# A change to a kernel

A Trainium2 kernel in raw Bass. Each change is traced through the code before it is run; then its result is given, and at the end why.

## The inputs

From the reference program:

~~~python
D_MODEL = 1024
BATCH = 1
SEQ = 256
DEPTH = 1
CHUNK = 64
CONV_CH = D_MODEL // 2
CONV_WIDTH = 31
RET_HEADS = 8
RET_DV = (D_MODEL // 2) // RET_HEADS
RET_DK = RET_DV // 2
D_MIX = CONV_CH + RET_HEADS * RET_DV
N_MEM = 256
XATTN_HEADS = 4
XATTN_HEAD_DIM = D_MODEL // XATTN_HEADS
D_FF = 4 * D_MODEL
ROPE_BASE = 10000.0
EPS = 1e-6
IN_SPLITS = (CONV_CH, CONV_CH, RET_HEADS * RET_DK, RET_HEADS * RET_DK, RET_HEADS * RET_DV, RET_HEADS * RET_DV)
D_IN = sum(IN_SPLITS)
BRANCH_WIDTH = D_MODEL // 2
N_BRANCHES = 3
SB_HEADS = 8
SB_HEAD_DIM = BRANCH_WIDTH // SB_HEADS
SB_BLOCK = 128
SGU_LEN = 128
SGU_GROUPS = 4
SGU_GROUP_DIM = BRANCH_WIDTH // SGU_GROUPS
CONV_WIDTH_2 = 3
MEM_TOKENS = 256
XA_HEADS = 4
XA_HEAD_DIM = D_MODEL // XA_HEADS
FFN_HIDDEN = ((8 * D_MODEL // 3 + 255) // 256) * 256
W_QKV = 3 * BRANCH_WIDTH
W_SGU = 2 * BRANCH_WIDTH
W_CONV = 3 * BRANCH_WIDTH
W_GATES = N_BRANCHES * D_MODEL
IN_COLS = W_QKV + W_SGU + W_CONV + W_GATES
def setup_inputs(seed=0):
    out = dict(first_inputs(seed))
    for name, value in second_inputs(seed + 1).items():
        if name != "x":
            out[name + "_2"] = value
    return out
def setup_inputs(seed=0):
    import zlib
    import numpy as np
    out = dict(_drawn_inputs(seed))
    spreads = {}
    factors = {'conv_ln_w': 4.416,
     'conv_ln_b': 5.527,
     'ret_gn_w': 5.472,
     'norm_xattn_w': 8.0,
     'norm_mem_w': 8.0,
     'norm_mix_g_2': 2.737,
     'sgu_ln_g_2': 8.0,
     'sgu_ln_b_2': 8.0,
     'b_spatial_2': 8.0,
     'norm_xa_g_2': 8.0,
     'mem_norm_g_2': 8.0,
     'norm_ffn_g_2': 14.987,
     'final_g_2': 8.046,
     'norm_mlp_w': 3.385}
    for name, (base, spread) in spreads.items():
        noise = np.random.default_rng([zlib.crc32(name.encode()), seed]).standard_normal(out[name].shape)
        drawn = base * np.exp(spread * noise) if base else spread * noise
        out[name] = __import__('jax').numpy.asarray(drawn.astype(out[name].dtype))
    for name, factor in factors.items():
        out[name] = (out[name] * factor).astype(out[name].dtype)
    return out
~~~

## The kernel

This version passes the check below. Parts that the changes do not touch are left out, as marked.

~~~python
from contextlib import ExitStack
import numpy as np
import concourse.bass as bass
from concourse import mybir
F32 = mybir.dt.float32
F32R = mybir.dt.float32r
I32 = mybir.dt.int32
ACT = mybir.ActivationFunctionType
ALU = mybir.AluOpType
AX_X = mybir.AxisListType.X
P = 128
D = 1024
S = 256
TB = S // P
KD = D // P
HALF = D // 2
# ... lines 17 to 22 left out
RET_HEADS, RET_DK, RET_DV, CHUNK = 8, 32, 64, 64
ROPE_HALF = RET_DK // 2
XA_HEADS = 4
XA_SCALE = float(D // XA_HEADS) ** -0.5
D_FF = 4 * D
# ... lines 28 to 37 left out
FAR = 1.0e9
# ... lines 39 to 47 left out
I_OUT1 = 18
I_Q1, I_O1 = 22, 26
# ... lines 50 to 58 left out
R_MIX, R_XA, R_MLP, R_MIX2, R_XA2, R_FF2 = range(6)
# ... lines 60 to 64 left out
Q_MIX, Q_MEM, Q_XA, Q_MLP, Q_F, Q_MIX2, Q_MEM2, Q_XA2, Q_FF2, Q_FINAL = range(10)
def slab_places():
    place, uses, before, last, count = [], [], [], {}, {}
# ... lines 68 to 105 left out
def build(nc, a, out):
    with ExitStack() as ctx:
        arena = ctx.enter_context(nc.sbuf_tensor("arena", [P, ARENA_WORDS], F32))
        cursor = [0]
        def at(name, shape, off, dt=F32):
            assert off + int(np.prod(shape[1:])) <= ARENA_WORDS, (name, off)
            return nc.alloc_sbuf_tensor_at(name, shape, dt, offset=ARENA + 4 * off)
        def new(name, shape, dt=F32):
            t = at(name, shape, cursor[0], dt)
            cursor[0] += -(-int(np.prod(shape[1:])) // 8) * 8
# ... lines 116 to 119 left out
        h = new("h", [P, TB, D])
        xh = new("xh", [P, KD, S], F32R)
        xl = new("xl", [P, KD, S], F32R)
        xn0 = cursor[0]
        xn = new("xn", [P, TB, D])
        gain = new("gain", [P, D])
# ... lines 126 to 135 left out
        ln_g = new("ln_g", [P, HALF])
        ln_b = new("ln_b", [P, HALF])
        b_sp = new("b_sp", [P, SGU_GROUPS, P])
        ws_t = new("ws_t", [P, SGU_GROUPS, P])
        kv0 = cursor[0]
        kT = new("kT", [P, KD, NMEM])
        vm = new("vm", [P, 2, D])
        split0 = cursor[0]
        mem_h = new("mem_h", [P, KD, NMEM], F32R)
        mem_l = new("mem_l", [P, KD, NMEM], F32R)
        t0 = cursor[0]
        k_at, v_at = [(split0, split0 + 2 * D), (kv0, split0)], [(kv0, kv0 + 2 * D), (kv0 + 2 * D, split0 + 2 * D)]
        k_split = [[at(f"k{b + 1}_{part}", [P, KD, NMEM], off, F32R) for part, off in zip("hl", k_at[b])] for b in range(2)]
        v_split = [[at(f"v{b + 1}_{part}", [P, 2, D], off, F32R) for part, off in zip("hl", v_at[b])] for b in range(2)]
        u_pad = new("u_pad", [P, 4, CONV_W - 1 + S])
        c_acc = new("c_acc", [P, 4, S])
        c_tap = at("c_tap", [P, S], xn0)
        c_rest = at("c_rest", [P, S], xn0 + S)
        c_prod = at("c_prod", [P, TAP_BATCH, S], xn0 + 2 * S)
        rgs = new("rgs", [P, 4, S])
        mt0 = cursor[0]
        qkT = new("qkT", [P, 4, S])
        rv = new("rv", [P, TB, HALF])
        mem_tok = at("mem_tok", [P, 2, D], mt0)
        m1 = cursor[0]
        sig1 = at("sig1", [P, 2, S], m1)
        dist_i = at("dist_i", [P, S], kv0 + 2 * D, I32)
        rope_t = at("rope_t", [P, 4, 256], m1)
        dec = at("dec", [P, RET_HEADS, S], kv0)
        s_dec = at("s_dec", [P, 2, RET_COLS], m1 + 2 * S)
        n_v, n_y, n_t = (at(f"n_{x}", [P, S], m1 + S * i) for i, x in enumerate("vyt"))
        cursor[0] = m1 + 2 * S + 2 * RET_COLS
        dist = new("dist", [P, S])
        ang = new("ang", [P, 2, TB, ROPE_HALF])
        sincos = new("sincos", [P, 2, TB, ROPE_HALF])
        turns = new("turns", [P, TB, ROPE_HALF])
        pos_i = new("pos_i", [P, TB], I32)
        pos_f = new("pos_f", [P, TB])
        freq = new("freq", [P, ROPE_HALF])
        qk = at("qk", [P, TB, HALF], kv0 + 2 * D)
        ry = at("ry", [P, TB, HALF], kv0 + 2 * D)
        qkr = at("qkr", [P, TB, HALF], kv0 + 3 * D)
        ry_sq = at("ry_sq", [P, TB, HALF], kv0 + 3 * D)
        retT = at("retT", [P, 4, S], kv0 + 3 * D)
        c_sq = at("c_sq", [P, 4, S], t0)
        c_out = at("c_out", [P, 4, S], t0)
        rows_a = at("rows_a", [ROWS_A, P], kv0)
        rows_b = at("rows_b", [CONV_W * 4, P], kv0 + P)
        ws_rows = at("ws_rows", [P, SGU_GROUPS, P], kv0 + 2 * P)
        rows_g = at("rows_g", [KD * len(GAIN_COLS), P], kv0 + 6 * P)
        cursor[0] = t0
        q_h, q_l = new("q_h", [P, KD, S], F32R), new("q_l", [P, KD, S], F32R)
        prob = new("prob", [P, 2 * TB, NMEM])
        probT_h, probT_l = new("probT_h", [P, 2, 2, S], F32R), new("probT_l", [P, 2, 2, S], F32R)
        cursor[0] = t0
        ff_r = new("ff_r", [P, 2, 2 * S])
        ff_u = new("ff_u", [P, 2, 2 * S])
        hg_sq = at("hg_sq", [P, TB, D], t0)
        ff_h = at("ff_h", [P, 4, S], split0, F32R)
        ff_l = at("ff_l", [P, 4, S], split0 + D, F32R)
        cursor[0] = t0
        mem2_tok = at("mem2_tok", [P, 2, D], t0)
        qkT2 = new("qkT2", [P, 8, S])
        sb0 = cursor[0]
        mem2_h = at("mem2_h", [P, KD, NMEM], sb0, F32R)
        mem2_l = at("mem2_l", [P, KD, NMEM], sb0 + 2 * D, F32R)
        mem2_sq = at("mem2_sq", [P, 2, D], sb0)
# ... lines 203 to 208 left out
        y3_pad = at("y3_pad", [P, 4, CONV3 - 1 + S], kv0)
        cc_s = at("cc_s", [P, 2, S], kv0 + 4 * (CONV3 - 1 + S))
        acc3 = at("acc3", [P, 4, S], kv0 + 4 * (CONV3 - 1 + S) + 2 * S)
        merged = at("merged", [P, KD, S], kv0)
        vg = at("vg", [P, TB, HALF], kv0 + 3 * D)
        sig2 = at("sig2", [P, 4, S], kv0 + 3 * D)
        y_h = [at("ya_h", [P, 4, S], xn0, F32R), at("yb_h", [P, 4, S], split0, F32R),
               at("yc_h", [P, 4, S], split0 + 2 * D, F32R)]
        y_l = [at("ya_l", [P, 4, S], xn0 + D, F32R), at("yb_l", [P, 4, S], split0 + D, F32R),
               at("yc_l", [P, 4, S], split0 + 3 * D, F32R)]
# ... lines 219 to 226 left out
        r_mix, r_mem, r_xa, r_mlp, r_f, r_mix2, r_ff2 = (cols(2) for _ in range(7))
# ... lines 228 to 250 left out
        fill, const_ready, dist_ready, dist_set, freq_ready = sem("fill"), sem("const_ready"), sem("dist_ready"), sem("dist_set"), sem("freq_ready")
# ... lines 252 to 271 left out
        xo_ready, xo_hi, xo_lo = sem("xo_ready"), sem("xo_hi"), sem("xo_lo")
# ... lines 273 to 283 left out
        UPD = {I_OUT1: 0, I_O1: 1, I_FF1: 2, I_OUT2: 3, I_O2: 4, I_FF2: 5}
        @block.sync
        def _(sp):
# ... lines 287 to 294 left out
            def rows_b_form(w, row, col=0, n=D, nk=2):
# ... lines 296 to 325 left out
            for j in range(4):
                load(I_V1 + j, rows_b_form(a["xkv_w"], 256 * j, D))
            for j, k in enumerate(OUT1_ORDER):
                load(I_OUT1 + j, rows_b_form(a["w_out"], 256 * k))
            for j in range(4):
                load(I_Q1 + j, panel_a(a["xq_w"], 256 * j))
# ... lines 332 to 352 left out
            for n, br in enumerate(BRANCH_ORDER):
                for half in range(2):
                    i = I_BR + 6 * n + 3 * half
                    for j in range(2):
                        load(i + j, panel_a(w2, 8 * HALF + D * br + HALF * half + 256 * j))
# ... lines 358 to 391 left out
        def _(pool):
# ... lines 393 to 404 left out
            pool.iota(dist_i[:, :], pattern=[[1, S]], base=0, channel_multiplier=-1).then_inc(dist_ready, 1)
# ... lines 406 to 421 left out
            pool.memset(ws_t[CHUNK:P, :, 0:CHUNK], 0.0).then_inc(ws_masked, 1)
# ... lines 423 to 458 left out
        def _(pe):
# ... lines 460 to 484 left out
            def form_b_rows(i, k0, xt, tbs, first, last, step=0, n=D):
# ... lines 486 to 488 left out
                for kk in range(nk):
                    for tb in tbs:
                        t = slice(tb * P, (tb + 1) * P)
                        for half in range(n // HALF):
                            c = slice(half * HALF, (half + 1) * HALF)
                            mm = mm3(tok(2 * tb + half) if n == D else None, (xt[0][:, k0 + kk, t], xt[1][:, k0 + kk, t]),
                                     (wh[:, kk, c], wl[:, kk, c]), first and kk == 0, last and kk == nk - 1)
                return mm
            def form_b(i0, xt, order, ready, between, midway=None):
                for j in range(2):
                    ready(order[j])
                    form_b_rows(i0 + j, 2 * order[j], xt, (0, 1), j == 0, False).then_inc(slab_used, 1)
                if midway:
                    midway()
                for j in (2, 3):
                    ready(order[j])
                    mm = form_b_rows(i0 + j, 2 * order[j], xt, (0,), False, j == 3)
                mm.then_inc(tb0_done, 1)
                for j in (2, 3):
                    form_b_rows(i0 + j, 2 * order[j], xt, (1,), False, j == 3).then_inc(slab_used, 1)
                    if j == 2:
                        between()
# ... lines 511 to 530 left out
            def raw_transpose(n, tb, upd=None):
                for m, (bank, k0, k1) in enumerate(raw_pieces(n, tb)):
                    if upd is not None:
                        pe.wait_ge(h_updated, 6 * upd + 2 * tb + m + 1)
# ... lines 535 to 548 left out
            def x_attention(b, i_q, i_o, ready, between):
# ... lines 550 to 558 left out
                            mm = mm3(tok(u % 4)[:, 0:NMEM], [q[:, f, tb * P:(tb + 1) * P] for q in (q_h, q_l)],
                                     [k[:, f, :] for k in k_split[b]], kk == 0, kk == 1)
                        mm.then_inc(xs_ready, 1)
                def turn(hd):
                    for tb in range(TB):
                        u = TB * hd + tb
                        pe.wait_ge(xp_ready, 8 * b + u + 1)
                        for m in range(2):
                            mm = pe.transpose(feat(hd)[:, m * S + tb * P:m * S + (tb + 1) * P],
                                              prob[:, u % 4, m * P:(m + 1) * P], ident[:, :])
                    mm.then_inc(xp_t, 1)
                def values(hd):
                    pe.wait_ge(xpT_ready, 4 * b + hd + 1)
                    pe.wait_ge(*v_done[b])
                    for kk in range(2):
                        f = 2 * hd + kk
                        for m in range(2):
                            mm = mm3(feat(hd)[:, kk * S:(kk + 1) * S], [v[:, m, f * P:(f + 1) * P] for v in v_split[b]],
                                     [p[:, hd % 2, m, :] for p in (probT_h, probT_l)], m == 0, m == 1)
                    mm.then_inc(xo_ready, 1)
                form_a(i_q, (0,), (xh, xl), ready=ready)
                form_a(i_q + 1, (1,), (xh, xl))
                pe.wait_ge(*((v_ready, 4), (v2_lo, 4))[b])
# ... lines 582 to 600 stand in the diff
            pe.transpose(feat(3)[:, 0:KD], rows_g[0:KD, :], ident[0:KD, 0:KD]).then_inc(gains_t, 1)
            for tb in range(TB):
                pe.wait_ge(x_loaded[tb], 16)
                raw_transpose(R_MIX, tb)
            form_a(0, (0,), x_t, ready=raw_ready(R_MIX))
            form_a(1, (1,), x_t)
            spread(0, tok(0))
            form_a(2, (2,), x_t)
            pe.wait_ge(row_ready, 1)
            norm_transpose(N_MEM, mem_tok)
            pe.wait_ge(gains_ready, 1)
            form_a(3, (3,), x_t)
            pe.wait_ge(rows_loaded, 16 * (len(ROW_OF) + 2 + len(GAIN_COLS) - 1))
            normed(N_MEM)
            pe.transpose(tok(2)[:, 0:ROWS_A], rows_a[:, :], ident[0:ROWS_A, 0:ROWS_A])
            pe.transpose(tok(2)[:, P:P + 4 * CONV_W], rows_b[:, :], ident[0:4 * CONV_W, 0:4 * CONV_W])
            n = KD * len(GAIN_COLS)
            pe.transpose(tok(2)[:, 2 * P:2 * P + n], rows_g[:, :], ident[0:n, 0:n])
            for g in range(SGU_GROUPS):
                mm = pe.transpose(tok(3)[:, g * P:(g + 1) * P], ws_rows[:, g, :], ident[:, :])
            mm.then_inc(rows_t, 1)
            form_b_half(I_QK, 0, x_t)
            pe.wait_ge(cols_ready, 4)
# ... lines 624 to 689 left out
            form_b_rows(I_OUT1, 2 * OUT1_ORDER[0], x_t, (0,), True, False)
# ... lines 691 to 695 left out
            form_b_rows(I_OUT1, 2 * OUT1_ORDER[0], x_t, (1,), True, False).then_inc(slab_used, 1)
            form_b_rows(I_OUT1 + 1, 2 * OUT1_ORDER[1], x_t, (0, 1), False, False).then_inc(slab_used, 1)
            pe.wait_ge(conv_lo, 1)
            for j in (2, 3):
                mm = form_b_rows(I_OUT1 + j, 2 * OUT1_ORDER[j], x_t, (0,), False, j == 3)
            mm.then_inc(tb0_done, 1)
            pe.wait_ge(conv_lo, 2)
            for j in (2, 3):
                form_b_rows(I_OUT1 + j, 2 * OUT1_ORDER[j], x_t, (1,), False, j == 3).then_inc(slab_used, 1)
                if j == 2:
                    raw_transpose(R_XA, 0, UPD[I_OUT1])
            raw_transpose(R_XA, 1, UPD[I_OUT1])
            pe.wait_ge(k_ready, 4)
            x_attention(0, I_Q1, I_O1, raw_ready(R_XA), lambda: raw_transpose(R_MLP, 0, UPD[I_O1]))
            raw_transpose(R_MLP, 1, UPD[I_O1])
            def mlp1(g, first=False, last=False):
                step = 0 if first else 4 * g
                i = I_FF1
                for c in range(2):
                    if first:
                        pe.wait_ge(xo_lo, 4)
# ... lines 717 to 721 left out
                if last:
# ... lines 723 to 726 left out
                    for c in range(2):
                        form_b_rows(i + 2 + c, 2 * c, u_t, (1,), False, c == 1, step=step).then_inc(slab_used, 1)
                        if c == 0:
                            raw_transpose(R_MIX2, 0, UPD[I_FF1])
# ... lines 731 to 738 left out
            raw_transpose(R_MIX2, 1, UPD[I_FF1])
# ... lines 740 to 835 left out
            form_b(I_OUT2, x_t, range(4), lambda s: pe.wait_ge(merged_lo, 1 + s // 2),
                   lambda: raw_transpose(R_XA2, 0, UPD[I_OUT2]), second_memory)
# ... lines 838 to 840 left out
            raw_transpose(R_XA2, 1, UPD[I_OUT2])
# ... lines 842 to 848 left out
            x_attention(1, I_Q2, I_O2, None, lambda: raw_transpose(R_FF2, 0, UPD[I_O2]))
            raw_transpose(R_FF2, 1, UPD[I_O2])
# ... lines 851 to 860 left out
            pe.wait_ge(xo_lo, 8)
# ... lines 862 to 880 left out
        def _(act):
            count = [0]
            def after(ins):
                count[0] += 1
                ins.then_inc(act_step, 1)
                act.wait_ge(act_step, count[0])
            def hi(i, step=0, turn=0):
                s = PLACE[i]
                act.wait_ge(w_loaded[s], 16 * (USES[i] + 1) + 16 * turn)
                if BEFORE[i] is not None:
                    act.wait_ge(slab_used, BEFORE[i] + 1 + step)
                act.activation(w_hi[:, s, :], w_ring[:, s, :], ACT.Copy).then_inc(hi_done, 1)
            def norm_square(src, tb, use, junk=None):
                if use + tb > 0:
                    act.wait_ge(norm_sq, 2 * use + tb)
                act.activation(xn[:, tb, :] if junk is None else junk, src[:, tb, :], ACT.Square,
                               accum_out=sq_sum[:, 2 * use + tb:2 * use + tb + 1]).then_inc(norm_sq, 1)
# ... lines 898 to 902 left out
            def raw_split_hi(n, tb, which=range(4)):
                for m, (bank, k0, k1) in enumerate(raw_pieces(n, tb)):
# ... lines 905 to 907 left out
                    for k in range(k0, k1):
                        act.activation(xh[:, k, tb * P:(tb + 1) * P], tok(bank)[:, (k - k0) * P:(k - k0 + 1) * P], ACT.Copy,
# ... lines 910 to 915 left out
            def boundary(n, use, nxt):
                hi(nxt)
                hi(nxt + 1)
                raw_split_hi(n, 0)
                raw_split_hi(n, 1)
                hi(nxt + 2)
                for tb in range(TB):
                    norm_square(h, tb, use)
                hi(nxt + 3)
# ... lines 925 to 986 left out
            act.wait_ge(dist_set, 1)
            act.wait_ge(cols_ready, 4)
            for hd in range(RET_HEADS):
                act.activation(dec[:, hd, :], dist[:, :], ACT.Exp, scale=float(LOG_G[hd])).then_inc(dec_ready, 1)
# ... lines 991 to 1004 left out
            def values(i):
                used_slab(i + 3)
                for m in range(2):
                    for half in range(2):
                        v = vm if i == I_V1 else v_split[1][0]
                        act.activation(v[:, m, half * HALF:(half + 1) * HALF], tok(2 * m + half), ACT.Copy).then_inc(v_ready, 1)
# ... lines 1011 to 1026 left out
            tap_products(9)
            tap_products(10)
            act.wait_ge(ret_ready, 1)
            used_slab(I_RG + 1)
            act.activation(xh[:, 4:8, :], retT[:, :, :], ACT.Copy).then_inc(ret_hi, 1)
            hi(20)
            act.wait_ge(ret_lo, 1)
            values(I_V1)
            def conv_square(tb):
                t = slice(tb * P, (tb + 1) * P)
                act.wait_ge(conv_centred, tb + 1)
                act.activation(c_sq[:, :, t], c_acc[:, :, t], ACT.Square).then_inc(conv_squared, 1)
            hi(21)
            conv_square(0)
            conv_square(1)
            act.wait_ge(k_ready, 4)
            act.activation(k_split[0][0][:, :, :], kT[:, :, :], ACT.Copy).then_inc(k1_hi, 1)
            for tb in range(TB):
                t = slice(tb * P, (tb + 1) * P)
                act.wait_ge(conv_normed, tb + 1)
                for c in range(4):
                    ins = act.activation(c_out[:, c, t], c_acc[:, c, t], ACT.Silu, bias=cols_a[:, ROW_OF["conv_ln_b"] + c:ROW_OF["conv_ln_b"] + c + 1],
                                         scale=cols_a[:, ROW_OF["conv_ln_w"] + c:ROW_OF["conv_ln_w"] + c + 1])
# ... lines 1050 to 1059 stand in the diff
                    act.activation(q_h[:, 2 * j:2 * j + 2, :], blocks(feat(j)), ACT.Copy).then_inc(xq_hi, 1)
                    if j < 3:
                        hi(i_o + j)
                def exps(hd):
                    for u in range(TB * hd, TB * hd + TB):
                        act.wait_ge(xmax_ready, 8 * b + u + 1)
                        act.activation(prob[:, u % 4, :], tok(u % 4)[:, 0:NMEM], ACT.Exp, bias=xneg[:, u:u + 1], scale=r_xa[:, u % TB:u % TB + 1],
                                       accum_out=xsum[:, u:u + 1]).then_inc(xexp_ready, 1)
                def p_t(hd):
                    act.wait_ge(xp_t, 4 * b + hd + 1)
                    if hd >= 2:
                        act.wait_ge(xo_ready, 4 * b + hd - 1)
                    act.activation(probT_h[:, hd % 2, :, :], blocks(feat(hd)), ACT.Copy).then_inc(xp_hi, 1)
                def out_hi(hd):
                    act.wait_ge(xo_ready, 4 * b + hd + 1)
                    act.activation(xh[:, 2 * hd:2 * hd + 2, :], blocks(feat(hd)), ACT.Copy).then_inc(xo_hi, 1)
                q(0)
# ... lines 1077 to 1092 stand in the diff
            x_attention(0, I_Q1, I_O1)
            boundary(R_MLP, Q_MLP, I_FF1)
            def mlp1(g, first=False, splits=True):
                step = 0 if first else 4 * g
                two = 0 if first else 2 * g
                for c in range(2):
                    act.wait_ge(slab_used, I_FF1 + c + 1 + step)
                    if not first:
                        act.wait_ge(ff_lo, two - 1 + c)
                    act.activation(ff_r[:, c, :], feat(c), ACT.Relu).then_inc(relu_ready, 1)
                    act.wait_ge(relu_ready, two + c + 1)
                    act.activation(ff_h[:, 2 * c:2 * c + 2, :], blocks(ff_r[:, c, :]), ACT.Square).then_inc(ff_hi, 1)
                    if splits:
                        hi(I_FF1 + 4 + c, step, 0 if first else g)
                if splits:
                    for c in range(2, 4):
                        hi(I_FF1 + 4 + c, step, 0 if first else g)
            mlp1(0, first=True)
            with act.Fori(1, G1 - 1) as g:
                mlp1(g)
            mlp1(G1 - 1, splits=False)
            hi(I_SBQK)
            hi(I_SBQK + 1)
# ... lines 1116 to 1191 left out
            def merged_split(half):
                act.wait_ge(merge_done, 5 + half)
                act.activation(xh[:, 4 * half:4 * half + 4, :], merged[:, 4 * half:4 * half + 4, :], ACT.Copy).then_inc(merged_hi, 1)
# ... lines 1195 to 1244 left out
            for j in range(4):
                hi(I_V2 + 4 + j)
                if j == 3:
                    values(I_V2)
            x_attention(1, I_Q2, I_O2)
            boundary(R_FF2, Q_FF2, I_FF2)
            row_copy(2, tok(0))
            def glu(g, i, first=False, last=False, step=0, turn=0):
                nxt = ff2_gate(1) if first else i + 3
                if last:
                    hi(N_SLABS - 1)
                elif not first:
                    hi(nxt, step, turn)
# ... lines 1258 to 1261 left out
                if not first and not last:
                    hi(nxt + 1, step, turn)
# ... lines 1264 to 1266 left out
                if not last:
                    hi(nxt + 2, step, turn)
# ... lines 1269 to 1271 left out
            with act.Fori(0, G2 - 4) as t:
                glu(t + 3, ff2_gate(3), step=3 * t, turn=t)
            glu(G2 - 1, ff2_gate(G2 - 1), last=True)
            for tb in range(TB):
                for half in range(2):
                    act.wait_ge(h_updated, 6 * UPD[I_FF2] + 2 * tb + half + 1)
# ... lines 1278 to 1282 left out
        def _(dve):
            count = [0]
            def after(ins):
                count[0] += 1
                ins.then_inc(dve_step, 1)
                dve.wait_ge(dve_step, count[0])
            def lo(i, step=0):
                s = PLACE[i]
                dve.wait_ge(hi_done, i + 1 + step)
                dve.tensor_tensor(w_lo[:, s, :], w_ring[:, s, :], w_hi[:, s, :].bitcast(F32), ALU.subtract).then_inc(lo_done, 1)
            def rsqrt(v, y, t):
                after(dve.tensor_scalar(y.bitcast(I32), v.bitcast(I32), -0.5, RSQRT_MAGIC, ALU.mult, ALU.add))
# ... lines 1295 to 1304 left out
            def raw_split_lo(n, tb, which=range(4)):
                t = slice(tb * P, (tb + 1) * P)
                for m, (bank, k0, k1) in enumerate(raw_pieces(n, tb)):
# ... lines 1308 to 1310 left out
                    for k in range(k0, k1):
                        dve.scalar_tensor_tensor(xl[:, k, t], tok(bank)[:, (k - k0) * P:(k - k0 + 1) * P], cols_g[:, KD * n + k:KD * n + k + 1],
                                                 xh[:, k, t].bitcast(F32), ALU.mult, ALU.subtract).then_inc(raw_lo, 1)
            def token_scales(use, r):
                dve.wait_ge(norm_sq, 2 * use + 2)
                after(dve.tensor_scalar(nv, sq_sum[:, 2 * use:2 * use + 2], 1.0 / D, EPS, ALU.mult, ALU.add))
# ... lines 1317 to 1322 left out
                dve.sem_inc(gain_used, 1)
            def scales_on_diagonal(r):
                for tb in range(TB):
                    dve.tensor_scalar(diag[:, tb, :], ident[:, :], r[:, tb:tb + 1], None, ALU.mult).then_inc(diag_ready, 1)
            def row_of_scales(n):
                return r_row[:, n, :].unsqueeze(1).broadcast_to([P, 2, S])
            def update(upd, last_slab, scale=None):
                def add(tb, part, parts):
                    if tb == 0:
                        dve.wait_ge(tb0_done, upd + 1)
                    else:
                        dve.wait_ge(slab_used, last_slab + 1)
                    n = D // parts
                    c = slice(part * n, (part + 1) * n)
                    new = tok(2 * tb + part * n // HALF)[:, part * n % HALF:part * n % HALF + n]
                    if scale is None:
                        ins = dve.tensor_tensor(h[:, tb, c], new, h[:, tb, c], ALU.add)
                    else:
                        ins = dve.scalar_tensor_tensor(h[:, tb, c], new, scale[:, tb:tb + 1], h[:, tb, c], ALU.mult, ALU.add)
                    ins.then_inc(h_updated, 1)
                def block(tb):
                    parts = 2 + 2 * tb
# ... lines 1345 to 1363 stand in the diff
            dve.tensor_tensor(w_lo[:, 0, first], w_ring[:, 0, first], w_hi[:, 0, first].bitcast(F32), ALU.subtract).then_inc(first_lo, 1)
            raw_split_lo(R_MIX, 0)
            raw_split_lo(R_MIX, 1, (0, 1))
            dve.wait_ge(hi_done, 1)
            dve.tensor_tensor(w_lo[:, 0, second], w_ring[:, 0, second], w_hi[:, 0, second].bitcast(F32), ALU.subtract).then_inc(lo_done, 1)
            raw_split_lo(R_MIX, 1, (2, 3))
            lo(1)
            token_scales(Q_MIX, r_mix)
            dve.wait_ge(const_ready, 1)
            scales_on_diagonal(r_mix)
            lo(2)
            token_scales(Q_MEM, r_mem)
            memory_rows(N_MEM, mem_tok, G_MEM, r_mem)
            def scaled_gate(j):
                dve.wait_ge(slab_used, 2 * j + 2)
                dve.wait_ge(row_ready, 1)
                dve.tensor_tensor(sig1[:, :, :], blocks(feat(2 * j + 1)), row_of_scales(0), ALU.mult).then_inc(sig_in, 1)
            def gate_conv(j):
                dve.wait_ge(sig_ready, j + 1)
                dve.wait_ge(pad_ready, 1)
                after(dve.tensor_tensor(sig1[:, :, :], sig1[:, :, :], row_of_scales(0), ALU.mult))
                after(dve.tensor_tensor(u_pad[:, 2 * j:2 * j + 2, CONV_W - 1:], blocks(feat(2 * j)), sig1[:, :, :], ALU.mult))
                dve.sem_inc(u_ready, 1)
            done = [0]
            order = [(k, c) for k in range(CONV_W) for c in range(2) if c == 0 or k < TAPS_DVE]
            order = [(k, c, order.index((k - 1, c)) if k else None) for k, c in order]
            def conv(n):
                for m in range(done[0], min(done[0] + n, len(order))):
                    k, c, prev = order[m]
                    if m == 0:
                        dve.wait_ge(u_ready, 2)
                        dve.wait_ge(cols_ready, 2)
                    tap, win = cols_b[:, 4 * k + c:4 * k + c + 1], u_pad[:, c, k:k + S]
                    if k == 0:
                        bias = cols_a[:, ROW_OF["conv_b"] + c:ROW_OF["conv_b"] + c + 1]
                        ins = dve.tensor_scalar(c_acc[:, c, :], win, tap, bias, ALU.mult, ALU.add)
                    else:
                        dve.wait_ge(conv_step, prev + 1)
                        ins = dve.scalar_tensor_tensor(c_acc[:, c, :], win, tap, c_acc[:, c, :], ALU.mult, ALU.add)
                    ins.then_inc(conv_step, 1)
                    done[0] = m + 1
# ... lines 1405 to 1413 stand in the diff
            after(dve.tensor_copy(pos_f[:, :], pos_i[:, :]))
            sin_a, cos_a = ang[:, 0, :, :], ang[:, 1, :, :]
            shape = [P, TB, ROPE_HALF]
            after(dve.tensor_tensor(sin_a, pos_f[:, :].unsqueeze(2).broadcast_to(shape), freq[:, :].unsqueeze(1).broadcast_to(shape), ALU.mult))
            after(dve.tensor_scalar(turns[:, :, :], sin_a, 1.0 / (2 * PI), ROUND, ALU.mult, ALU.add))
            after(dve.tensor_scalar(turns[:, :, :], turns[:, :, :], ROUND, None, ALU.subtract))
            for part in (TWO_PI_A, TWO_PI_B, TWO_PI_C):
                after(dve.scalar_tensor_tensor(sin_a, turns[:, :, :], -part, sin_a, ALU.mult, ALU.add))
# ... lines 1422 to 1431 stand in the diff
            scaled_gate(1)
            lo(6)
            gate_conv(1)
            lo(7)
            dve.wait_ge(sincos_ready, 1)
            dve.wait_ge(qk_ready, 2)
            for tb in range(TB):
                view = qk[:, tb, :].rearrange("p (g e f) -> p g e f", e=2, f=ROPE_HALF)
                res = qkr[:, tb, :].rearrange("p (g e f) -> p g e f", e=2, f=ROPE_HALF)
                t = [rope_t[:, j, :].rearrange("p (g f) -> p g f", f=ROPE_HALF) for j in range(4)]
                sin, cos = (sincos[:, e, tb, :].unsqueeze(1).broadcast_to([P, 2 * RET_HEADS, ROPE_HALF]) for e in range(2))
                dve.tensor_tensor(t[0], view[:, :, 0, :], cos, ALU.mult)
                dve.tensor_tensor(t[1], view[:, :, 1, :], sin, ALU.mult)
                dve.tensor_tensor(t[2], view[:, :, 0, :], sin, ALU.mult)
                after(dve.tensor_tensor(t[3], view[:, :, 1, :], cos, ALU.mult))
                dve.tensor_tensor(res[:, :, 0, :], t[0], t[1], ALU.subtract)
                after(dve.tensor_tensor(res[:, :, 1, :], t[2], t[3], ALU.add))
# ... lines 1449 to 1454 stand in the diff
            def ret_decay(hd):
                dve.wait_ge(ret_s, hd + 1)
                dve.wait_ge(dec_ready, hd + 1)
                if hd >= 2:
                    dve.wait_ge(ret_pv, hd - 1)
                sc = RET_DK ** -0.5
                dve.scalar_tensor_tensor(s_dec[:, hd % 2, 0:S], tok(hd % 4)[:, 0:S], sc, dec[:, hd, :], ALU.mult, ALU.mult)
                after(dve.scalar_tensor_tensor(s_dec[:, hd % 2, S:S + P], tok(hd % 4)[:, S:S + P], sc, dec[:, hd, 0:P], ALU.mult, ALU.mult))
                dve.sem_inc(s_dec_ready, 1)
            def scaled_gate_ret(j):
                dve.wait_ge(slab_used, I_RG + j + 1)
                dve.tensor_tensor(rgs[:, 2 * j:2 * j + 2, :], blocks(feat(j)), row_of_scales(0), ALU.mult).then_inc(rg_in, 1)
            ret_decay(0)
            ret_decay(1)
            scaled_gate_ret(0)
            conv(8)
            lo(12)
            scaled_gate_ret(1)
            for j in range(1, 4):
                ret_decay(2 * j)
                ret_decay(2 * j + 1)
                conv(7)
# ... lines 1477 to 1505 left out
            dve.tensor_tensor(xl[:, 4:8, :], retT[:, :, :], xh[:, 4:8, :].bitcast(F32), ALU.subtract).then_inc(ret_lo, 1)
# ... lines 1507 to 1512 left out
                t = slice(tb * P, (tb + 1) * P)
                dve.wait_ge(conv_mean, tb + 1)
                dve.scalar_tensor_tensor(c_acc[:, :, t], feat(3 - 2 * tb)[:, 0:P].unsqueeze(1).broadcast_to([P, 4, P]), -1.0 / HALF,
                                         c_acc[:, :, t], ALU.mult, ALU.add).then_inc(conv_centred, 1)
            lo(20)
            def conv_rsqrt(tb):
                t = slice(tb * P, (tb + 1) * P)
                dve.wait_ge(conv_var, tb + 1)
                after(dve.tensor_scalar(n_v[:, t], feat(2 * tb)[:, 0:P], 1.0 / HALF, EPS, ALU.mult, ALU.add))
                rsqrt(n_v[:, t], n_y[:, t], n_t[:, t])
            def conv_norm(tb):
                t = slice(tb * P, (tb + 1) * P)
                dve.wait_ge(conv_centred, tb + 1)
                dve.tensor_tensor(c_acc[:, :, t], c_acc[:, :, t], n_y[:, t].unsqueeze(1).broadcast_to([P, 4, P]), ALU.mult).then_inc(conv_normed, 1)
            def conv_rest(tb):
                t = slice(tb * P, (tb + 1) * P)
                dve.wait_ge(conv_hi, tb + 1)
                dve.tensor_tensor(xl[:, 0:4, t], c_out[:, :, t], xh[:, 0:4, t].bitcast(F32), ALU.subtract).then_inc(conv_lo, 1)
            conv_rsqrt(0)
            conv_norm(0)
            conv_rsqrt(1)
            conv_rest(0)
# ... lines 1535 to 1541 stand in the diff
                    for u in range(TB * hd, TB * hd + TB):
                        dve.wait_ge(xs_ready, 8 * b + u + 1)
                        after(dve.tensor_reduce(xmax[:, u:u + 1], tok(u % 4)[:, 0:NMEM], AX_X, ALU.max))
                        dve.tensor_scalar(xneg[:, u:u + 1], xmax[:, u:u + 1], r_xa[:, u % TB:u % TB + 1], -1.0, ALU.mult, ALU.mult).then_inc(xmax_ready, 1)
                def normalise(hd):
                    for u in range(TB * hd, TB * hd + TB):
                        dve.wait_ge(xexp_ready, 8 * b + u + 1)
                        after(dve.reciprocal(xinv[:, u:u + 1], xsum[:, u:u + 1]))
                        dve.tensor_scalar(prob[:, u % 4, :], prob[:, u % 4, :], xinv[:, u:u + 1], None, ALU.mult).then_inc(xp_ready, 1)
                def out_lo(hd):
                    dve.wait_ge(xo_hi, 4 * b + hd + 1)
                    f = slice(2 * hd, 2 * hd + 2)
                    dve.tensor_tensor(xl[:, f, :], blocks(feat(hd)), xh[:, f, :].bitcast(F32), ALU.subtract).then_inc(xo_lo, 1)
                def q_lo(j):
                    dve.wait_ge(xq_hi, 4 * b + j + 1)
                    f = slice(2 * j, 2 * j + 2)
                    dve.tensor_tensor(q_l[:, f, :], blocks(feat(j)), q_h[:, f, :].bitcast(F32), ALU.subtract).then_inc(xq_ready, 1)
                def p_lo(hd):
# ... lines 1560 to 1586 stand in the diff
            boundary(R_MLP, UPD[I_O1], I_O1 + 3, Q_MLP, r_mlp, I_FF1)
            after(dve.tensor_tensor(r_mlp, r_mlp, r_mlp, ALU.mult))
            def mlp1(g, first=False, splits=True):
                step = 0 if first else 4 * g
                two = 0 if first else 2 * g
                for c in range(2):
                    dve.wait_ge(relu_ready, two + c + 1)
                    dve.tensor_tensor(ff_u[:, c, :], ff_r[:, c, :], ff_r[:, c, :], ALU.mult).then_inc(relu_sq, 1)
                    dve.wait_ge(relu_sq, two + c + 1)
                    dve.wait_ge(ff_hi, two + c + 1)
                    f = slice(2 * c, 2 * c + 2)
                    dve.tensor_tensor(ff_l[:, f, :], blocks(ff_u[:, c, :]), ff_h[:, f, :].bitcast(F32), ALU.subtract).then_inc(ff_lo, 1)
                    if splits:
                        lo(I_FF1 + 4 + c, step)
                if splits:
                    for c in range(2, 4):
                        lo(I_FF1 + 4 + c, step)
            mlp1(0, first=True)
            with dve.Fori(1, G1 - 1) as g:
                mlp1(g)
            mlp1(G1 - 1, splits=False)
            _, update_block = update(UPD[I_FF1], I_SBQK - 1, r_mlp)
# ... lines 1609 to 1615 left out
            dve.wait_ge(h_updated, 6 * UPD[I_FF1] + 6)
# ... lines 1617 to 1625 left out
            after(dve.tensor_scalar(nv, nv, 1.0 / D, EPS, ALU.mult, ALU.add))
# ... lines 1627 to 1747 left out
            def merged_split(half):
                dve.wait_ge(merged_hi, half + 1)
                f = slice(4 * half, 4 * half + 4)
                dve.tensor_tensor(xl[:, f, :], merged[:, f, :], xh[:, f, :].bitcast(F32), ALU.subtract).then_inc(merged_lo, 1)
# ... lines 1752 to 1795 left out
            _, update_block = update(UPD[I_OUT2], I_OUT2 + 3)
# ... lines 1797 to 1805 left out
            token_scales(Q_XA2, r_xa)
            after(dve.tensor_scalar(r_xa, r_xa, XA_SCALE, None, ALU.mult))
# ... lines 1808 to 1823 left out
            boundary(R_FF2, UPD[I_O2], I_O2 + 3, Q_FF2, r_ff2, I_FF2)
            scales_on_diagonal(r_ff2)
            def glu(g, i, first=False, last=False, step=0):
                nxt = ff2_gate(1) if first else i + 3
# ... lines 1828 to 1833 left out
                elif not first:
                    lo(nxt, step)
# ... lines 1836 to 1840 left out
                if not first and not last:
                    lo(nxt + 1, step)
# ... lines 1843 to 1845 left out
                if not last:
                    lo(nxt + 2, step)
# ... lines 1848 to 1853 left out
            add, _ = update(UPD[I_FF2], N_SLABS - 1, r_ff2)
            dve.wait_ge(gain_loaded, 16 * (G_FINAL + 1))
            for tb in range(TB):
                for half in range(2):
                    add(tb, half, 2)
                for half in range(2):
                    c = slice(half * HALF, (half + 1) * HALF)
                    dve.wait_ge(h_updated, 6 * UPD[I_FF2] + 2 * tb + half + 1)
# ... lines 1862 to 1865 left out
                after(dve.tensor_scalar(v, v, 1.0 / D, EPS, ALU.mult, ALU.add))
# ... lines 1867 to 1869 left out
def kernel(**inputs):
# ... lines 1871 to 1878 left out
    out = nc.dram_tensor("out", (1, S, D), F32, kind="ExternalOutput").ap()
# ... lines 1880 to 1882 left out
~~~

## The check

Each version is built for the chip and then run in the instruction-level simulator with its race detector on. The run must end, and the outputs must be finite and agree with the reference within bounds. A version can fail by a data race, a semaphore race, a deadlock, NaN or inf, wrong values, a read of memory that it has not written, or a refusal by the build. The simulator fills memory that was never written with NaN and refuses most reads of bytes that still belong to an earlier tile.

## Change 1, to the kernel above

~~~diff
--- before.py
+++ after.py
@@ -582,19 +582,23 @@
                 scores(0)
                 form_a(i_q + 2, (2,), (xh, xl))
                 scores(1)
+                turn(0)
                 form_a(i_q + 3, (3,), (xh, xl))
-                turn(0)
-                turn(1)
                 scores(2)
                 values(0)
+                turn(1)
                 scores(3)
                 values(1)
                 turn(2)
-                turn(3)
-                values(2)
-                values(3)
                 pe.wait_ge(xexp_ready, 8 * (b + 1))
-                form_b(i_o, (xh, xl), range(4), lambda s: pe.wait_ge(xo_lo, 4 * b + s + 1), between)
+                def head(s):
+                    if s == 1:
+                        turn(3)
+                        values(2)
+                    if s == 2:
+                        values(3)
+                    pe.wait_ge(xo_lo, 4 * b + s + 1)
+                form_b(i_o, (xh, xl), range(4), head, between)
             x_t, m_t = (xh, xl), (mem_h, mem_l)
             pe.wait_ge(const_ready, 1)
             pe.wait_ge(gain_mix_loaded, 16)
@@ -1050,10 +1054,10 @@
                     ins.then_inc(conv_out, 1)
                 act.wait_ge(conv_out, 4 * tb + 4)
                 act.activation(xh[:, 0:4, t], c_out[:, :, t], ACT.Copy).then_inc(conv_hi, 1)
+            boundary(R_XA, Q_XA, I_Q1)
             act.wait_ge(k1_lo, 1)
             act.wait_ge(v_ready, 4)
             act.activation(v_split[0][0][:, :, :], vm[:, :, :], ACT.Copy).then_inc(v1_hi, 1)
-            boundary(R_XA, Q_XA, I_Q1)
             def x_attention(b, i_q, i_o):
                 def q(j):
                     used_slab(i_q + j)
@@ -1077,16 +1081,16 @@
                 q(1)
                 exps(0)
                 q(2)
+                p_t(0)
                 exps(1)
                 q(3)
-                p_t(0)
                 p_t(1)
-                hi(i_o + 3)
                 exps(2)
+                exps(3)
                 out_hi(0)
-                exps(3)
                 out_hi(1)
                 p_t(2)
+                hi(i_o + 3)
                 p_t(3)
                 out_hi(2)
                 out_hi(3)
@@ -1345,19 +1349,20 @@
                     for part in range(parts):
                         add(tb, part, parts)
                 return add, block
-            def boundary(n, upd, last_slab, use, r, nxt, second_first=True):
+            def boundary(n, upd, last_slab, use, r, nxt):
                 _, update_block = update(upd, last_slab)
                 lo(nxt)
-                if second_first:
+                if n != R_XA:
                     lo(nxt + 1)
                 for tb in range(TB):
                     update_block(tb)
                     raw_split_lo(n, tb)
-                if not second_first:
+                if n == R_XA:
                     lo(nxt + 1)
                 lo(nxt + 2)
                 token_scales(use, r)
-                lo(nxt + 3)
+                if n != R_XA:
+                    lo(nxt + 3)
             dve.wait_ge(gains_ready, 1)
             first, second = slice(0, SLAB // 2), slice(SLAB // 2, SLAB)
             dve.wait_ge(first_hi, 1)
@@ -1405,9 +1410,9 @@
             scaled_gate(0)
             lo(3)
             lo(4)
-            gate_conv(0)
             norm_split_lo(N_MEM, 0, mem_h, mem_l)
             norm_split_lo(N_MEM, 1, mem_h, mem_l)
+            gate_conv(0)
             lo(5)
             dve.wait_ge(pos_loaded, 16)
             dve.wait_ge(freq_ready, ROPE_HALF)
@@ -1422,10 +1427,6 @@
             after(dve.tensor_scalar(sin_a, sin_a, SIN_MAX, -SIN_MAX, ALU.min, ALU.max))
             after(dve.scalar_tensor_tensor(cos_a, sin_a, -1.0, sin_a, ALU.mult, ALU.max))
             dve.tensor_scalar(cos_a, cos_a, -1.0, PI / 2, ALU.mult, ALU.add).then_inc(ang_ready, 1)
-            dve.wait_ge(dist_ready, 1)
-            after(dve.tensor_copy(dist[:, :], dist_i[:, :]))
-            after(dve.scalar_tensor_tensor(dist[:, :], dist[:, :], -1.0, dist[:, :], ALU.mult, ALU.max))
-            dve.memset(dist[CHUNK:P, 0:CHUNK], FAR).then_inc(dist_set, 1)
             dve.wait_ge(cols_ready, 3)
             both = cols_g[:, KD * R_MIX2:KD * (R_MIX2 + 1)]
             dve.tensor_tensor(both, both, cols_g[:, KD * C_F:KD * (C_F + 1)], ALU.mult).then_inc(gain_product, 1)
@@ -1449,6 +1450,10 @@
                 dve.sem_inc(rope_ready, 1)
             lo(8)
             lo(9)
+            dve.wait_ge(dist_ready, 1)
+            after(dve.tensor_copy(dist[:, :], dist_i[:, :]))
+            after(dve.scalar_tensor_tensor(dist[:, :], dist[:, :], -1.0, dist[:, :], ALU.mult, ALU.max))
+            dve.memset(dist[CHUNK:P, 0:CHUNK], FAR).then_inc(dist_set, 1)
             conv(12)
             lo(10)
             lo(11)
@@ -1535,7 +1540,7 @@
             conv_norm(1)
             lo(21)
             conv_rest(1)
-            boundary(R_XA, UPD[I_OUT1], I_OUT1 + 3, Q_XA, r_xa, I_Q1, second_first=False)
+            boundary(R_XA, UPD[I_OUT1], I_OUT1 + 3, Q_XA, r_xa, I_Q1)
             after(dve.tensor_scalar(r_xa, r_xa, XA_SCALE, None, ALU.mult))
             def x_attention(b, i_o):
                 def maxima(hd):
@@ -1560,27 +1565,29 @@
                     dve.wait_ge(xp_hi, 4 * b + hd + 1)
                     dve.tensor_tensor(probT_l[:, hd % 2, :, :], blocks(feat(hd)), probT_h[:, hd % 2, :, :].bitcast(F32), ALU.subtract).then_inc(xpT_ready, 1)
                 q_lo(0)
+                if b == 0:
+                    lo(I_Q1 + 3)
                 lo(i_o)
                 q_lo(1)
                 lo(i_o + 1)
                 maxima(0)
                 normalise(0)
                 q_lo(2)
+                p_lo(0)
                 lo(i_o + 2)
                 maxima(1)
                 normalise(1)
                 q_lo(3)
-                p_lo(0)
+                maxima(2)
                 p_lo(1)
-                maxima(2)
+                maxima(3)
                 normalise(2)
                 out_lo(0)
-                maxima(3)
                 normalise(3)
                 out_lo(1)
                 p_lo(2)
+                lo(i_o + 3)
                 p_lo(3)
-                lo(i_o + 3)
                 out_lo(2)
                 out_lo(3)
             x_attention(0, I_O1)
~~~

### Trace

1. Hunks in order.
- PE `x_attention`: `turn(0)` moves before `form_a(i_q + 3)`. `turn(1)` moves after `values(0)`. `turn(3)`, `values(2)` and `values(3)` move into `form_b`'s ready callback. Touches feat and tok banks, prob slots, xp_t, xo_ready.
- ACT: `boundary(R_XA, ...)` moves before the v1 copy (k1_lo, v_ready, v1_hi).
- ACT `x_attention`: `p_t(0)` earlier, `exps(3)` before `out_hi(0)`, `hi(i_o + 3)` after `p_t(2)`.
- DVE `boundary`: the flag becomes `n == R_XA`, and `lo(nxt + 3)` is skipped there.
- DVE: `gate_conv(0)` moves after the two `norm_split_lo(N_MEM, ...)`.
- DVE: the dist block (dist_ready, dist_i, dist, dist_set) leaves the angle section and goes after `lo(9)`.
- DVE: the R_XA call drops its flag.
- DVE `x_attention`: `lo(I_Q1 + 3)` added for b == 0; p_lo, maxima and `lo(i_o + 3)` reordered.

2. PE/ACT/DVE order in attention, b = 0. Can `turn(0)` before the fourth projection block? It waits `xp_ready` for u = 0, 1. DVE reaches `normalise(0)` after `q_lo(0)`, `lo(25)`, `lo(26)`, `q_lo(1)`, `lo(27)`, `maxima(0)`. These need hi(25) from ACT's boundary, hi(26) and hi(27) from `q(0)` and `q(1)`, and scores(0). None needs slab 25's product. ACT then does `q(2)` and `p_t(0)`, both available before `form_a(i_q + 3)`. No cycle here.

3. Middle: PE runs scores(2), values(0), turn(1), scores(3), values(1), turn(2). DVE runs `q_lo(3)`, `maxima(2)`, `p_lo(1)`, `maxima(3)`. `p_lo(1)` needs turn(1), which needs normalise(1) and values(0), and values(0) needs xpT_ready 1 from `p_lo(0)`, already issued. `maxima(3)` needs scores(3), which DVE does not hold back. ACT's `exps(3)` needs xmax_ready 8, given before DVE waits for `out_hi(0)`. This closes.

4. Are prob slots overwritten early? `exps(2)` writes slots 0, 1 and `exps(3)` slots 2, 3. ACT passes `p_t(0)` and `p_t(1)` first, hence `act.wait_ge(xp_t, 4 * b + hd + 1)` with value 2: both turns have finished reading. For probT, `p_t(2)` and `p_t(3)` wait xo_ready 1 and 2.

5. Tail: form_b slab 0 waits xo_lo 1, and its tok banks are free by `pe.wait_ge(xexp_ready, 8 * (b + 1))`. `head(1)` runs turn(3) (xp_ready 8, from normalise(3), after out_lo(0)) and values(2) (xpT_ready 3), then waits xo_lo 2. `head(2)` runs values(3), needing xpT_ready 4. `p_lo(3)` follows lo(29), and hi(29) precedes `p_t(3)`, which waits xp_t 4 from turn(3). `out_lo(2)` waits xo_hi 3, after values(2). `head(3)` waits xo_lo 4. No cycle. The inserted matmuls write feat banks, while form_b accumulates in tok banks. The Trainium skill's PSUM page puts a `first_mm` clear within one bank, so the open group keeps its bits.

6. Does skipping `lo(nxt + 3)` disturb lo_done? For R_XA the lo order is 22, 23, 24, then 25 in `x_attention(0, ...)`, then 26. The sequence is unchanged. R_MLP and R_FF2 keep all four.

7. ACT boundary before v1: v1_h lies on kT (kv0) and still waits `k1_lo`. v_ready 4 comes from ACT's own `values(I_V1)`. The boundary needs OUT1, its h update and its raw transposes, none visibly fed by v1_hi. Pool's part is left out. Nothing printed breaks.

8. `gate_conv(0)` later: sig1 at m1 lies past mem_tok (mt0 to mt0 + 2048 = m1). `scaled_gate(1)` still follows it on DVE, and u_ready 2 still precedes `conv`. The waits inside norm_split are left out, and no printed wait makes them depend on u_ready.

9. The dist block. `dist_i = at("dist_i", [P, S], kv0 + 2 * D, I32)` covers words kv0+2048 to kv0+2303. `qk = at("qk", [P, TB, HALF], kv0 + 2 * D)` covers kv0+2048 to kv0+3071. All 256 words of dist_i coincide with the first half of qk[:, 0, :]. Who uses them, and when?

10. Before the change DVE ran `tensor_copy(dist, dist_i)` and incremented dist_set, then went on to `scaled_gate(1)`, lo(6), gate_conv(1), lo(7) and only then `dve.wait_ge(qk_ready, 2)`. The indices were taken before the rotary section. Now DVE waits `qk_ready` 2, reads `qk[:, tb, :]` for both tb, runs lo(8) and lo(9), and only then copies dist_i. When qk_ready is 2, both token blocks of qk have been written, the first of them over those words.

11. Could the writer of qk wait for the dist copy? If it waited dist_set, directly or behind `act.wait_ge(dist_set, 1)`, it could not give qk_ready 2, because DVE sets dist_set only after passing that wait: a hang. The writer's lines are left out. The printed dist_set wait stands just before the `dec` loop, which has a need of its own for dist. With the qk copy in front of it, the rotary wait passes and there is no hang.

12. Is the late read a race? It is ordered after the qk write by qk_ready. The remaining pair is Pool's `iota` write against the qk write, now without the DVE wait on dist_ready between them. DVE has however waited `freq_ready` and `pad_ready`, both possibly signalled by Pool after the iota. That order is left out. So this stays possible.

13. Values: dist_i is int32, so the copy converts the bit patterns of projection floats, magnitudes around 1e9. The next line takes `max(-dist, dist)`. Then `dec = exp(LOG_G * dist)`, LOG_G being the log of a decay below one, underflows to 0 nearly everywhere instead of giving gamma^|t - s|. `s_dec` is then scores times zero and the retention sum vanishes. Results stay finite: exp of a large negative is 0, and the norms add EPS. The retention half of the w_out input is lost, far outside a tolerance.

14. Weighing: the attention reorder holds in steps 2 to 6. The dist move fails on every schedule, because its source is overwritten before the read. The most likely form is finite wrong values. A hang follows if the unseen qk writer sits behind dist_set, and a reported race if nothing orders Pool's iota with the qk write. Forecast: the run ends with wrong retention decay.

Verdict before the run: it gives wrong values (chance of passing: 5 in 100).

### Result

The version read memory that it had not written, or went out of bounds.

~~~text
RuntimeError: Attempt to read data for sbuf tensor dist_i_93 (id: 51) accessed memory that's potentially conflicting with
  - qk_107 (line 112, 
~~~

## Trying a fix

Steps 9 and 10 found this fault: the refused tensor dist_i_93 is the source of the copy moved below `lo(9)`, and qk_107 is the tensor lying over it. The message is cut after line 112. Only the copy must return; the rest of the block reads `dist` alone.

~~~diff
--- before.py
+++ after.py
@@ -1428,4 +1428,6 @@
             after(dve.scalar_tensor_tensor(cos_a, sin_a, -1.0, sin_a, ALU.mult, ALU.max))
             dve.tensor_scalar(cos_a, cos_a, -1.0, PI / 2, ALU.mult, ALU.add).then_inc(ang_ready, 1)
+            dve.wait_ge(dist_ready, 1)
+            after(dve.tensor_copy(dist[:, :], dist_i[:, :]))
             dve.wait_ge(cols_ready, 3)
             both = cols_g[:, KD * R_MIX2:KD * (R_MIX2 + 1)]
@@ -1451,6 +1453,4 @@
             lo(8)
             lo(9)
-            dve.wait_ge(dist_ready, 1)
-            after(dve.tensor_copy(dist[:, :], dist_i[:, :]))
             after(dve.scalar_tensor_tensor(dist[:, :], dist[:, :], -1.0, dist[:, :], ALU.mult, ALU.max))
             dve.memset(dist[CHUNK:P, 0:CHUNK], FAR).then_inc(dist_set, 1)
~~~

The copy again precedes `scaled_gate(1)`, so whatever ordered it before the qk write in the passing kernel likely still does. `dist` shares no words with `qk`, and the refused read came after `lo(9)` with `dist_set` still unset, so the later absolute value and memset block nothing before that point. The `after` counts keep their total. The risk left is a second fault in the reordered attention or in the earlier ACT boundary, which this run may not have reached. Chance of passing: 84 in 100.

The patched version passed the check.

The run confirms that with the copy back in the angle section the whole check passes; the patched version was not run on a chip. The patch cures the fault: the indices are taken before the rotary section waits for `qk`. It gives up the late copy; the absolute value, the memset and `dist_set` stay after `lo(9)`. The forecast's ordering of the copy before the qk write is a guess at left-out lines. The attention hunks passed together, none tested alone.

## Why change 1 failed

The rule comes from the check: most reads are refused when their bytes now belong to another tensor's write. In the passing kernel the copy into `dist` stood before `dve.wait_ge(qk_ready, 2)`, so the indices could be read first. What holds the `qk` write back until that copy is done stands in left-out lines.

A chip would be harmed: the code orders the `qk` writes before the late read, which would take float bits as distances. How wrong its output would be is not run.

The trace in hindsight. Steps 9 and 10 found the overlap and the inverted order. The wrong turn is in steps 13 and 14: "The most likely form is finite wrong values." That assumed the overwritten bytes would be read and carried through the exponential. The check's own text says the simulator "refuses most reads of bytes that still belong to an earlier tile". With `qk` written under another name at the same offset, the run stops at the copy, before `dec` exists. The printed offsets of `dist_i` and `qk`, set against the check's list of failures, give a refused read.

Step 13's arithmetic describes what the data would do with no such refusal; it is not run. Step 11's possible hang did not occur: the late copy was reached with `dist_set` still unset. Step 12's possible race of Pool's `iota` with the `qk` write was not reported. In the patched version the two still share bytes, but DVE's wait on `dist_ready` and its copy stand before `scaled_gate(1)` again, as in the passing kernel.

To carry over. When a read moves later past a wait or a signal, list every tensor whose bytes overlap its source and ask whether one of them may have been written by then. If the code orders that write before the read, forecast the refused read first, not the values it would have given. If nothing orders the two, a race is possible as well.
